# A change to a kernel

A Trainium2 kernel in Tile for eight cores. Each change is traced through the code before it is run; then its result is given, and at the end why.

## The inputs

From the reference program:

~~~python
D_MODEL = 2048
BATCH = 1
SEQ = 256
DEPTH = 1
CHUNK = 64
MEM_LEN = 256
FOX_HEADS = 8
FOX_HEAD_DIM = 128
FOX_WIDTH = FOX_HEADS * FOX_HEAD_DIM
LRU_WIDTH = 1024
LRU_BLOCKS = 8
LRU_BLOCK_DIM = LRU_WIDTH // LRU_BLOCKS
LRU_CONV = 4
LRU_C = 8.0
MEM_HEADS = 4
MEM_HEAD_DIM = 256
MEM_WIDTH = MEM_HEADS * MEM_HEAD_DIM
N_BRANCH = 3
BRANCH_WIDTH = 1024
FFN_HIDDEN = 5632
FFN_CONV = 3
Q_BLOCK = 128
EPS = 1e-6
IN_COLS = 3 * FOX_WIDTH + FOX_HEADS + 2 * LRU_WIDTH + MEM_WIDTH + N_BRANCH * D_MODEL
kernel_name = 'fox_rglru_mem_gated_hybrid'
~~~

The reference program's inputs, by name, type and shape, before any split over the cores:

~~~text
x: bfloat16 [1, 256, 2048]
mem: bfloat16 [1, 256, 2048]
g_mix: bfloat16 [1, 2048]
w_in: bfloat16 [1, 2048, 12296]
b_f: bfloat16 [1, 8]
g_q_fox: bfloat16 [1, 128]
g_k_fox: bfloat16 [1, 128]
w_lru_conv: bfloat16 [1, 4, 1024]
b_lru_conv: bfloat16 [1, 1024]
w_rg_a: bfloat16 [1, 8, 128, 128]
b_rg_a: bfloat16 [1, 8, 128]
w_rg_x: bfloat16 [1, 8, 128, 128]
b_rg_x: bfloat16 [1, 8, 128]
lru_lambda: bfloat16 [1, 1024]
g_mem: bfloat16 [1, 2048]
w_mem_kv: bfloat16 [1, 2048, 2048]
g_q_mem: bfloat16 [1, 256]
g_k_mem: bfloat16 [1, 256]
b_gate: bfloat16 [1, 3, 2048]
w_branch: bfloat16 [1, 3, 1024, 2048]
w_out: bfloat16 [1, 2048, 2048]
g_ffn: bfloat16 [1, 2048]
w_ffn_up: bfloat16 [1, 2048, 11264]
w_ffn_conv: bfloat16 [1, 3, 11264]
b_ffn_conv: bfloat16 [1, 11264]
w_ffn_down: bfloat16 [1, 5632, 2048]
~~~

## The kernel

This version passes the check below. Parts that the changes do not touch are left out, as marked.

~~~python
import concourse.bass as bass
from concourse import mybir
from concourse.libnrt import logical_to_physical_core_id
BF = mybir.dt.bfloat16
F32 = mybir.dt.float32
ACT = mybir.ActivationFunctionType
OP = mybir.AluOpType
AX = mybir.AxisListType
EPS = 1e-6
ALL = ("core_a", "core_b", "hbm")
def input_shard_spec():
    return {
        "mem": (None, ALL, None),
        "b_f": (None, ALL),
# ... lines 15 to 18 left out
        "w_rg_x": (None, ALL, None, None),
        "b_rg_x": (None, ALL, None),
        "lru_lambda": (None, ALL),
        "b_gate": (None, None, ALL),
        "w_branch": (None, None, None, ALL),
        "w_out": (None, None, ALL),
        "g_ffn": (None, ALL),
        "w_ffn_down": (None, None, ALL),
    }
def _phys(arm, r):
    base = arm.logical - arm.logical % 8
    return logical_to_physical_core_id(base + r, arm.node_id_4) % 8
# ... lines 31 to 37 stand in the diff
    with ExitStack() as es:
        P = es.enter_context(tc.sbuf_pool(name="P", bufs=1))
        W = es.enter_context(tc.sbuf_pool(name="W", bufs=2))
        PS = es.enter_context(tc.psum_pool(name="PS", bufs=4))
        def mmt(name, w=512):
            return PS.tile([128, w], F32, name=name, tag="mm", bufs=4)
        def smt(name, w=512, dt=F32):
# ... lines 45 to 51 stand in the diff
            if ph not in phases:
                ld = S.preload_act_table_set(SETS[(ph + 1) % 2])
                for i in phases.get(ph - 1, [None])[1:]:
                    tc.add_manual_dep(ld.ins, i.ins.name, NOSYNC, reason="table")
                phases[ph] = [ld]
            i = S.activation(*a, **k)
            tc.add_manual_dep(i.ins, phases[ph][0].ins.name, NOSYNC, reason="table")
            phases[ph].append(i)
            return i
        MEMT = P.tile([128, 8, 16, 32], BF, name="MEMT")
        QK = P.tile([128, 2, 256], F32, name="QK")
        VL = P.tile([128, 2, 256], F32, name="VL")
        LG = P.tile([128, 256], F32, name="LG")
        MQ = P.tile([128, 2, 128], F32, name="MQ")
        KV = P.tile([128, 2, 2, 256], F32, name="KV")
        EF = P.tile([128, 8, 256], BF, name="EF")
        EL = P.tile([128, 8, 256], BF, name="EL")
        EM = P.tile([128, 8, 2, 128], BF, name="EM")
# ... lines 70 to 72 left out
        shared = [MEMT, QK, VL, LG, MQ, KV, EF, EL, EM, *EMG, *EX, SSA]
        mview = MEMT[:].rearrange("p r k t -> p (r k t)").rearrange("p (h r f) -> p h r f", h=2, r=8)
        EH = [mview[:, 0], mview[:, 1], EM[:].rearrange("p r d q -> p r (d q)"), EMG[0][:], EMG[1][:]]
        EHM = EF[0:64]
        OUT = [EX[0][:], EX[1][:]]
        ident = P.tile([128, 128], BF, name="ident")
        id32 = P.tile([128, 128], F32, name="id32")
        ones = P.tile([128, 128], BF, name="ones")
        ones32 = P.tile([128, 128], F32, name="ones32")
        tri = W.tile([128, 256], F32, name="tri", tag="t32", bufs=8)
        msk = P.tile([128, 128], F32, name="msk")
# ... lines 84 to 89 left out
        eps_c, one_c, tiny_c = cst[:, 0:1], cst[:, 1:2], cst[:, 2:3]
        dummy = P.tile([128, 1], F32, name="dummy")
        act(1, dummy[:], one_c, ACT.Ln)
        V.memset(ones[:], 1.0)
        wz = W.tile([128, 512], BF, name="wz", tag="junk2", bufs=1)
        V.memset(wz[:], 0.0)
        V.memset(ones32[:], 1.0)
        V.memset(tri[:], 1.0)
        V.memset(msk[:], 0.0)
        V.memset(b4[:], 1.0)
        V.memset(ident[:], 0.0)
        G.affine_select(out=ident[:], in_=ident[:], pattern=[[-1, 128]], compare_op=OP.not_equal, fill=1.0, base=0, channel_multiplier=1)
        V.tensor_copy(out=id32[:], in_=ident[:])
        G.affine_select(out=b4[:], in_=b4[:], pattern=[[-4, 32], [0, 4]], compare_op=OP.is_ge, fill=0.0, base=0, channel_multiplier=1)
        G.affine_select(out=b4[:], in_=b4[:], pattern=[[4, 32], [0, 4]], compare_op=OP.is_ge, fill=0.0, base=3, channel_multiplier=-1)
        G.affine_select(out=tri[:, 0:128], in_=tri[:, 0:128], pattern=[[1, 128]], compare_op=OP.is_ge, fill=0.0, base=0, channel_multiplier=-1)
        G.affine_select(out=msk[:], in_=msk[:], pattern=[[-1, 128]], compare_op=OP.is_ge, fill=-1e30, base=0, channel_multiplier=1)
        hist, bulk, small = [], [], []
        SYNC = mybir.DependencyInfo(mybir.DependencyClass.Sync, mybir.DependencyReason.DATA)
        def wdma(dst, src, win=2):
            bulk.append((dst, src, win))
        def sdma(dst, src):
            small.append((dst, src))
        def flush(per):
            while bulk:
                dst, src, win = bulk.pop(0)
                d = nc.sync.dma_start(out=dst, in_=src)
                if len(hist) >= win:
                    tc.add_manual_dep(d.ins, hist[-win].ins.name, SYNC, reason="pace")
                hist.append(d)
                for _ in range(per):
                    if small:
                        dst, src = small.pop(0)
                        nc.sync.dma_start(out=dst, in_=src)
        def wtile(name):
            return W.tile([128, 16, 256], BF, name=name, tag="w", bufs=6)
# ... lines 126 to 129 left out
            for i in range(pieces):
                wdma(t[:, i * n:(i + 1) * n, :], r[:, i * n:(i + 1) * n, :])
            return t
        def col(w, off, n=256):
            return w[0, :, bass.ds(off, n)]
        s1 = P.tile([128, 128], BF, name="s1")
        nc.sync.dma_start(out=s1[0:16, :], in_=ins["g_mix"][0].rearrange("(r p) -> r p", p=128))
        nc.sync.dma_start(out=s1[16:32, :], in_=ins["g_mem"][0].rearrange("(r p) -> r p", p=128))
        xt = W.tile([128, 2, 2048], BF, name="xt", tag="w", bufs=6)
        xr_ = ins["x"][0].rearrange("(t p) f -> p t f", p=128)
        for i in range(4):
            nc.sync.dma_start(out=xt[:, :, i * 512:(i + 1) * 512], in_=xr_[:, :, i * 512:(i + 1) * 512])
# ... lines 142 to 153 stand in the diff
        row(16, 1, ins["g_q_fox"][:, :])
        row(17, 1, ins["g_k_fox"][:, :])
        row(15, 1, ins["lru_lambda"][:, :])
        row(8, 4, ins["w_lru_conv"][0])
        row(12, 1, ins["b_lru_conv"][:, :])
        row(13, 1, ins["b_rg_a"][0])
        row(14, 1, ins["b_rg_x"][0])
        row(0, 6, ins["b_gate"][0].rearrange("n (c p) -> (n c) p", p=128))
# ... lines 162 to 167 stand in the diff
        s3 = P.tile([128, 128], BF, name="s3")
        cw, cb = ins["w_ffn_conv"], ins["b_ffn_conv"]
        for h in range(2):
            o = pid * 704 + h * 5632
            for v in range(4):
                src = (cw[0, v:v + 1, bass.ds(o, 704)] if v < 3 else cb[:, bass.ds(o, 704)])
                sdma(s3[h * 20 + v * 5:h * 20 + v * 5 + 5, :], src[0, 0:640].rearrange("(i p) -> i p", p=128))
                sdma(s3[40 + v:41 + v, h * 64:h * 64 + 64], src[:, 640:704])
        xown = P.tile([128, 2, 256], BF, name="xown")
# ... lines 177 to 183 stand in the diff
        wbr1 = P.tile([128, 8, 256], BF, name="wbr1")
        wbr = [wbr0[:, 0:8, :], wbr0[:, 8:16, :], wbr1[:]]
        rb = ins["w_branch"][0].rearrange("n (r p) f -> p (n r) f", p=128)
        for i in range(3):
            wdma(wbr[i], rb[:, i * 8:(i + 1) * 8, :])
        wo = wload("wo", ins["w_out"][0])
        wup = P.tile([128, 16, 2, 704], BF, name="wup")
        ru = ins["w_ffn_up"]
        for c0, c1 in ((0, 384), (384, 704)):
            for h in range(2):
                for k in range(4):
                    wdma(wup[:, k * 4:(k + 1) * 4, h, c0:c1],
                         ru[0, k * 512:(k + 1) * 512, bass.ds(pid * 704 + h * 5632 + c0, c1 - c0)].rearrange("(k p) f -> p k f", p=128))
        wd = []
        rd8 = ins["w_ffn_down"][0].rearrange("(r q) f -> r q f", r=8)
        for i in range(3):
            t = wtile(f"wd{i}")
            wd.append(t)
# ... lines 202 to 207 left out
        flush(2)
# ... lines 209 to 212 left out
        def ag(dst, src, pat="R p f -> S p R f"):
            s = next(semi)
            inc = cc.remote_dma_broadcast_einops(dst[:], src, remote_sem=s, repeat=pat, local_sem=done)
            cc.wait_inc(s, inc, acquire=[dst[:]])
            sent.append((src, nc.gpsimd.remote_dma_broadcast_local_sem_inc))
        def p2p(plan, src_tile, acquire):
            s = next(semi)
            for arm in tc.SwitchCoreId([mybir.EngineType.Pool], n=128):
                rank, rid = arm.logical % 8, arm.pa.rid
                me, other = _phys(arm, rank), _phys(arm, rank ^ 1)
                tr, m = [], 0
                for (src, dst, to_me, ne) in plan(rank % 2):
                    mask = ((1 << ne) - 1) << m
                    m += ne
                    tr.append(bass.RemoteDMATransfer(dma_engine_mask=mask, srcs=[src], dsts=[
                        bass.Dst(dst, rid=rid, pnc=me if to_me else other, write_sem=s.sem)]))
                cc.remote_dma_fused(tr, local_sem=done)
            cc.wait_inc(s, 16, acquire=[t[:] for t in acquire], expected_ns=2000)
            sent.append((src_tile[:], 16))
        warm = smt("warm")
        for i in range(8):
            T.matmul(warm[:], lhsT=ones[:], rhs=wz[:], start=True, stop=True)
        g1p = tpt("g1p")
        T.transpose(g1p[:, 0:32], s1[0:32, :], ident[0:32, 0:32])
        g1 = P.tile([128, 32], F32, name="g1")
        V.tensor_copy(out=g1[:], in_=g1p[:, 0:32])
        hT = P.tile([128, 16, 256], BF, name="hT")
        ssx = P.tile([128, 2, 2], F32, name="ssx")
        for kt in range(16):
# ... lines 242 to 248 stand in the diff
                last_v = V.tensor_scalar(hT[:, kt, :], tp[:], g1[:, kt:kt + 1], None, OP.mult)
        junk = W.tile([128, 1024], BF, name="junk", tag="t64", bufs=3)
        junkv = W.tile([128, 1024], BF, name="junkv", tag="t64", bufs=3)
# ... lines 252 to 257 stand in the diff
        ssx2 = P.tile([128, 2], F32, name="ssx2")
        V.tensor_reduce(ssx2[:], ssx[:], AX.X, OP.add)
# ... lines 260 to 295 stand in the diff
        act(1, mln[:], mbp[:, 0:1], ACT.Ln, bias=eps_c, scale=1.0 / 2048)
        act(1, mln[:], mln[:], ACT.Exp, scale=-0.5)
        V.tensor_scalar(memt[:], memt[:], mln[:], None, OP.mult)
# ... lines 299 to 354 stand in the diff
        V.tensor_copy(out=g2[:], in_=g2p[:, 0:22])
        hb = P.tile([128, 8], F32, name="hb")
        V.tensor_scalar(hb[:, 0:6], g2[:, 0:6], 0.5, None, OP.mult)
        V.tensor_scalar(hb[:, 6:8], g2[:, 13:15], 0.5, None, OP.mult)
        gqs = P.tile([128, 3], F32, name="gqs")
        V.tensor_scalar(gqs[:, 0:1], g2[:, 16:17], 128.0 ** -0.5, None, OP.mult)
        V.tensor_scalar(gqs[:, 1:3], g2[:, 18:20], 1.0 / 16, None, OP.mult)
        lm = P.tile([128, 5], F32, name="lm")
        lam = g2[:, 15:16]
        V.tensor_scalar(lm[:, 0:1], lam, -1.0, None, OP.mult)
        V.tensor_tensor(lm[:, 1:2], lam, lm[:, 0:1], OP.min)
        act(1, lm[:, 2:3], lm[:, 1:2], ACT.Exp)
        act(1, lm[:, 3:4], lm[:, 2:3], ACT.Ln, bias=one_c)
        V.scalar_tensor_tensor(lm[:, 4:5], lm[:, 0:1], 0.0, lm[:, 3:4], OP.max, OP.add)
        V.tensor_scalar(lm[:, 4:5], lm[:, 4:5], 4.0, None, OP.mult)
        sq = W.tile([128, 2, 256], BF, name="sq", tag="junk2", bufs=1)
        S.activation(sq[:], QK[:], ACT.Square)
        np_ = smt("np")
        T.matmul(np_[:], lhsT=ones[:], rhs=sq[:].rearrange("p a b -> p (a b)"), start=True, stop=True)
        rs = W.tile([128, 2, 256], F32, name="rs", tag="t64", bufs=3)
        act(1, rs[:].rearrange("p a b -> p (a b)"), np_[:], ACT.Ln, bias=eps_c, scale=1.0 / 128)
        act(1, rs[:], rs[:], ACT.Exp, scale=-0.5)
# ... lines 377 to 389 stand in the diff
            pn = W.tile([128, 256], BF, name=name + "n", tag="pn", bufs=2)
            V.tensor_reduce(nm[:, 0:1], logits, AX.X, OP.max, negate=True)
            act(ph, pr[:, 0:n], logits, ACT.Exp, bias=nm[:, 0:1], accum_out=nm[:, 1:2])
# ... lines 393 to 446 stand in the diff
        hs = f32t("hs")
        V.tensor_tensor_scan(hs[:], aa[:], ux[:], 0.0, OP.mult, OP.add)
# ... lines 449 to 512 stand in the diff
            if n == 1:
                return EL[:, k, :]
            return EM[:, (k // 2) * 2:(k // 2) * 2 + 2, k % 2, :]
        for ct in range(2):
            acc = None
            for n in range(3):
                ps = mmt(f"pb{ct}{n}")
                for k in range(8):
                    T.matmul(ps[:, 0:256], lhsT=wbr[n][:, k, ct * 128:(ct + 1) * 128], rhs=brhs(n, k), start=(k == 0), stop=(k == 7))
                gt = W.tile([128, 256], F32, name=f"gt{ct}{n}", tag="t32", bufs=8)
                V.scalar_tensor_tensor(gt[:], tg[:, n * 2 + ct, :], 1.0, ps[:, 0:256], OP.add, OP.mult)
                if acc is None:
                    acc = gt
                elif n == 1:
                    V.tensor_tensor(acc[:], acc[:], gt[:], OP.add)
                else:
                    V.tensor_tensor(acc[:], acc[:], gt[:], OP.add)
                    mg = W.tile([128, 256], BF, name=f"mg{ct}", tag="b16", bufs=12)
                    V.tensor_scalar(mg[:], acc[:], 0.5, None, OP.mult)
            ag(EMG[ct], mg[:])
        px = [mmt(f"px{o}") for o in range(2)]
        for ct in range(2):
            for o in range(2):
                for R in range(8):
                    T.matmul(px[o][:, 0:256], lhsT=wo[:, 2 * R + ct, o * 128:(o + 1) * 128], rhs=EMG[ct][:, R, :],
                             start=(ct == 0 and R == 0), stop=False)
        x2T = [P.tile([128, 256], BF, name=f"x2T{o}") for o in range(2)]
        sp = smt("sp")
        for o in range(2):
            for t in range(2):
                T.matmul(px[o][:, t * 128:(t + 1) * 128], lhsT=xown[:, t, o * 128:(o + 1) * 128], rhs=ident[:], start=False, stop=(t == 1))
            xg = W.tile([128, 256], BF, name=f"xg{o}", tag="b16", bufs=12)
            V.tensor_scalar(xg[:], px[o][:, 0:256], g2[:, 6 + o:7 + o], None, OP.mult)
            ag(EX[o], xg[:])
            S.activation(x2T[o][:], px[o][:, 0:256], ACT.Copy)
            s_ = W.tile([128, 256], BF, name=f"s2q{o}", tag="s2q", bufs=2)
            S.activation(s_[:], px[o][:, 0:256], ACT.Square)
            T.matmul(sp[0:1, 0:256], lhsT=ones[:, 0:1], rhs=s_[:], start=(o == 0), stop=(o == 1))
        ssr = P.tile([1, 256], F32, name="ssr")
        V.tensor_copy(out=ssr[:], in_=sp[0:1, 0:256])
        ag(SSA, ssr[:], "R p f -> S (R p) f")
        sp2 = smt("sp2")
        T.matmul(sp2[:, 0:256], lhsT=ones32[0:8, :], rhs=SSA[:], start=True, stop=True)
# ... lines 556 to 565 stand in the diff
                return wmx[:, k, :, :].rearrange("p a b -> p (a b)")
            return wup[:, k, 0 if kind == "a" else 1, i * 128:(i + 1) * 128]
        order = [(kd, i) for i in range(5) for kd in ("a", "v")] + [("m", 5)]
        pu = {}
        last_u = [None]
        def mm_up(t, ps, half):
            for R in range(8):
                T.matmul(ps[:, 0:256], lhsT=up_w(t[0], t[1], 2 * R + half), rhs=EX[half][:, R, :],
                         start=(half == 0 and R == 0), stop=(half == 1 and R == 7))
        def evac_up(t, ps):
            kd, i = t
            if kd == "m":
                c = [g3[:, 40 + v:41 + v] for v in range(4)]
            else:
                b = 0 if kd == "a" else 20
                c = [g3[:, b + v * 5 + i:b + v * 5 + i + 1] for v in range(4)]
            z = W.tile([128, 256], F32, name=f"z{kd}{i}", tag="t32", bufs=8)
            V.tensor_tensor(z[:], ps[:, 0:256], r2[:], OP.mult)
            u = W.tile([128, 256], F32, name=f"u{kd}{i}", tag="t32", bufs=8)
            S.activation(u[:], z[:], ACT.Identity, bias=c[3], scale=c[2])
            V.scalar_tensor_tensor(u[:, 1:256], z[:, 0:255], c[1], u[:, 1:256], OP.mult, OP.add)
            last_u[0] = V.scalar_tensor_tensor(u[:, 2:256], z[:, 0:254], c[0], u[:, 2:256], OP.mult, OP.add)
            return u
        for t in order[:4]:
            pu[t] = mmt(f"pu{t[0]}{t[1]}")
            mm_up(t, pu[t], 0)
        glu = {}
        for n, t in enumerate(order):
            if n >= 4:
                pu[t] = mmt(f"pu{t[0]}{t[1]}")
# ... lines 596 to 598 left out
            if n == 3:
                for q in range(4):
                    cpy = V.tensor_copy(out=wmx[:, q * 4:(q + 1) * 4], in_=wup[:, q * 4:(q + 1) * 4, :, 640:704])
                    tc.add_manual_dep(cpy.ins, last_u[0].ins.name, NOSYNC, reason="order")
            kd, i = t
            if kd == "m":
                ga = W.tile([128, 256], F32, name="gam", tag="t32", bufs=8)
                act(6, ga[0:64, :], u[0:64, :], ACT.Gelu_apprx_tanh)
                hm = W.tile([128, 256], BF, name="hm", tag="b16", bufs=12)
                V.tensor_tensor(hm[0:64, :], ga[0:64, :], u[64:128, :], OP.mult)
                ag(EHM, hm[0:64, :])
            elif kd == "a":
                ga = W.tile([128, 256], F32, name=f"ga{i}", tag="t32", bufs=8)
                act(6, ga[:], u[:], ACT.Gelu_apprx_tanh)
                glu[i] = ga
            else:
                h = W.tile([128, 256], BF, name=f"h{i}", tag="b16", bufs=12)
                V.tensor_tensor(h[:], glu[i][:], u[:], OP.mult)
                ag(EH[i], h[:])
        po = [mmt(f"po{t}") for t in range(2)]
        for t in range(2):
            for o in range(2):
                T.matmul(po[t][:, o * 128:(o + 1) * 128], lhsT=x2T[o][:, t * 128:(t + 1) * 128], rhs=ident[:],
                         start=(o == 0), stop=False, skip_group_check=True)
        def down(t, pc):
            w, b = (wd[2], 8) if pc == 5 else (wd[pc // 2], (pc % 2) * 8)
            for R in range(8):
                if pc == 5:
                    l, r = EHM[:, R, t * 128:(t + 1) * 128], w[0:64, b + R, :]
                else:
                    l, r = EH[pc][:, R, t * 128:(t + 1) * 128], w[:, b + R, :]
                T.matmul(po[t][:, 0:256], lhsT=l, rhs=r, start=False, stop=(pc == 5 and R == 7), skip_group_check=True)
# ... lines 631 to 633 left out
        for t in range(2):
            ot = W.tile([128, 256], BF, name=f"ot{t}", tag="b16", bufs=12)
            V.tensor_copy(out=ot[:], in_=po[t][:, 0:256])
            ag(OUT[t], ot[:])
# ... lines 638 to 640 left out
~~~

## The check

Each version is built for the chip and then run in the instruction-level simulator with its race detector on. The run must end, and the outputs must be finite and agree with the reference within bounds. A version can fail by a data race, a semaphore race, a deadlock, NaN or inf, wrong values, a read of memory that it has not written, or a refusal by the build. The simulator fills memory that was never written with NaN and refuses most reads of bytes that still belong to an earlier tile. Tile gives a tile its slot at its first write; tiles of one tag take their slots in the order in which the code first writes them, while other ready work may be reordered; a deadlock over slots is found when the kernel is built.

## Change 1, to the kernel above

~~~diff
--- before.py
+++ after.py
@@ -31,7 +31,20 @@
 def kernel(tc, ins, outs):
     nc = tc.nc
     out = outs[0]
-    V, S, G, T = nc.vector, nc.scalar, nc.gpsimd, nc.tensor
+    V, S, G = nc.vector, nc.scalar, nc.gpsimd
+    NOSYNC = mybir.DependencyInfo(mybir.DependencyClass.NoSync, mybir.DependencyReason.DATA)
+    class InOrder:
+        prev = None
+        def _put(self, i):
+            if self.prev is not None:
+                tc.add_manual_dep(i.ins, self.prev.ins.name, NOSYNC, reason="order")
+            self.prev = i
+            return i
+        def matmul(self, *a, **k):
+            return self._put(nc.tensor.matmul(*a, **k))
+        def transpose(self, *a, **k):
+            return self._put(nc.tensor.transpose(*a, **k))
+    T = InOrder()
     pid = nc.sync.partition_id()
     w_in = ins["w_in"]
     from contextlib import ExitStack
@@ -45,7 +58,6 @@
             return PS.tile([128, w], dt, name=name, tag="sm", bufs=2)
         def tpt(name, w=512):
             return PS.tile([128, w], BF, name=name, tag="tp", bufs=2)
-        NOSYNC = mybir.DependencyInfo(mybir.DependencyClass.NoSync, mybir.DependencyReason.DATA)
         phases = {}
         SETS = ["natural_log_exp_and_others", "gelu_apprx_tanh_and_others"]
         def act(ph, *a, **k):
@@ -142,12 +154,10 @@
         j256 = (pid // 2) * 256
         par = pid % 2
         wA = wload("wA", col(w_in, j256 + par * 1024))
+        flush(0)
         memt = P.tile([128, 512], BF, name="memt")
         sdma(memt[:], ins["mem"][0].rearrange("t (q d) -> (t q) d", q=4))
         wff = P.tile([128, 16, 1], BF, name="wff")
-        sdma(wff[:], col(w_in, pid + 3072, 1).rearrange("(k p) f -> p k f", p=128))
-        bft = P.tile([1, 1], BF, name="bft")
-        sdma(bft[:], ins["b_f"][:, :])
         s2 = P.tile([128, 128], BF, name="s2")
         def row(r0, n, src):
             sdma(s2[r0:r0 + n, :], src)
@@ -162,6 +172,9 @@
         row(6, 2, ins["g_ffn"][0].rearrange("(c p) -> c p", p=128))
         row(18, 2, ins["g_q_mem"][0].rearrange("(c p) -> c p", p=128))
         row(20, 2, ins["g_k_mem"][0].rearrange("(c p) -> c p", p=128))
+        sdma(wff[:], col(w_in, pid + 3072, 1).rearrange("(k p) f -> p k f", p=128))
+        bft = P.tile([1, 1], BF, name="bft")
+        sdma(bft[:], ins["b_f"][:, :])
         wra = P.tile([128, 2, 128], BF, name="wra")
         sdma(wra[:, 0, :], ins["w_rg_a"][0, 0])
         sdma(wra[:, 1, :], ins["w_rg_x"][0, 0])
@@ -177,7 +190,7 @@
         sdma(xown[:], ins["x"][0, :, bass.ds(pid * 256, 256)].rearrange("(t p) f -> p t f", p=128))
         wB = wload("wB", col(w_in, j256 + par * 1032 + 2048))
         wC = wload("wC", col(w_in, j256 + par * 1024 + 4104))
-        flush(3)
+        flush(4)
         wKV = wload("wKV", col(ins["w_mem_kv"], j256 + par * 1024))
         wG = [wload(f"wG{n}", col(w_in, pid * 256 + (6152 + n * 2048))) for n in range(3)]
         wbr0 = wtile("wbr0")
@@ -242,7 +255,7 @@
             tag = ("tp", "mm", "sm", "mm")[kt % 4]
             tp = PS.tile([128, 256], BF, name=f"xtp{kt}", tag=tag, bufs=4 if tag == "mm" else 2)
             for t in range(2):
-                last_t = T.transpose(tp[:, t * 128:(t + 1) * 128], xt[:, t, kt * 128:(kt + 1) * 128], ident[:])
+                T.transpose(tp[:, t * 128:(t + 1) * 128], xt[:, t, kt * 128:(kt + 1) * 128], ident[:])
             if kt % 2:
                 last_s = S.activation(hT[:, kt, :], tp[:], ACT.Copy, scale=g1[:, kt:kt + 1])
             else:
@@ -252,6 +265,7 @@
         for i in range(2):
             q = S.activation(junk[:], xt[:, 0, i * 1024:(i + 1) * 1024], ACT.Square, accum_out=ssx[:, 0, i:i + 1])
             tc.add_manual_dep(q.ins, last_s.ins.name, NOSYNC, reason="order")
+            last_s = q
             q = V.scalar_tensor_tensor(junkv[:], xt[:, 1, i * 1024:(i + 1) * 1024], 1.0, xt[:, 1, i * 1024:(i + 1) * 1024], OP.mult, OP.mult,
                                        accum_out=ssx[:, 1, i:i + 1])
             tc.add_manual_dep(q.ins, last_v.ins.name, NOSYNC, reason="order")
@@ -260,36 +274,39 @@
         lnx = P.tile([128, 2], F32, name="lnx")
         rstdx = P.tile([128, 2], F32, name="rstdx")
         act(1, lnx[:], ssx2[:], ACT.Ln, bias=eps_c, scale=1.0 / 2048)
-        act(1, rstdx[:], lnx[:], ACT.Exp, scale=-0.5)
+        rx = act(1, rstdx[:], lnx[:], ACT.Exp, scale=-0.5)
         dg = W.tile([128, 256], F32, name="dg", tag="t32", bufs=8)
         for t in range(2):
             V.tensor_scalar(dg[:, t * 128:(t + 1) * 128], id32[:], rstdx[:, t:t + 1], None, OP.mult)
+        def block(name, w, rhs, hooks={}):
+            ps = mmt(name)
+            for u in range(32):
+                if u in hooks:
+                    hooks[u]()
+                ct, k = u // 16, u % 16
+                T.matmul(ps[:, ct * 256:(ct + 1) * 256], lhsT=w[:, k, ct * 128:(ct + 1) * 128], rhs=rhs(k),
+                         start=(k == 0), stop=(k == 15))
+            return ps
+        def hk(k):
+            return hT[:, k, :]
+        def evac(name, ps):
+            o = W.tile([128, 2, 256], F32, name=name, tag="po", bufs=4)
+            V.tensor_tensor(o[:], ps[:].rearrange("p (c t) -> p c t", c=2), rB2, OP.mult)
+            return o
+        def pair(o, dst):
+            return lambda odd: [(o[:, odd, :], dst[:, odd, :], True, 8), (o[:, 1 - odd, :], dst[:, odd, :], False, 8)]
+        pA = block("pA", wA, hk)
         rbp = smt("rbp")
         T.matmul(rbp[:, 0:256], lhsT=ones32[:], rhs=dg[:], start=True, stop=True)
         rB = P.tile([128, 256], F32, name="rB")
         V.tensor_copy(out=rB[:], in_=rbp[:, 0:256])
         rB2 = rB[:].unsqueeze(1).to_broadcast([128, 2, 256])
-        prev_pe = [last_t]
-        def after(i, prev):
-            tc.add_manual_dep(i.ins, prev[0].ins.name, NOSYNC, reason="order")
-        def proj(name, w):
-            ps = mmt(name)
-            for ct in range(2):
-                for k in range(16):
-                    m = T.matmul(ps[:, ct * 256:(ct + 1) * 256], lhsT=w[:, k, ct * 128:(ct + 1) * 128], rhs=hT[:, k, :],
-                                 start=(k == 0), stop=(k == 15))
-                    after(m, prev_pe)
-            prev_pe[0] = m
-            o = W.tile([128, 2, 256], F32, name=name + "o", tag="po", bufs=4)
-            V.tensor_tensor(o[:], ps[:].rearrange("p (c t) -> p c t", c=2), rB2, OP.mult)
-            return o
-        def pair(o, dst):
-            return lambda odd: [(o[:, odd, :], dst[:, odd, :], True, 8), (o[:, 1 - odd, :], dst[:, odd, :], False, 8)]
-        oA = proj("pA", wA)
+        oA = evac("oA", pA)
         p2p(pair(oA, QK), oA, [QK])
         msq = W.tile([128, 512], BF, name="msq", tag="junk2", bufs=1)
         mss = P.tile([128, 1], F32, name="mss")
-        S.activation(msq[:], memt[:], ACT.Square, accum_out=mss[:])
+        q = S.activation(msq[:], memt[:], ACT.Square, accum_out=mss[:])
+        tc.add_manual_dep(q.ins, rx.ins.name, NOSYNC, reason="order")
         mbp = smt("mbp")
         T.matmul(mbp[:, 0:1], lhsT=b4[:], rhs=mss[:], start=True, stop=True)
         mln = P.tile([128, 1], F32, name="mln")
@@ -299,56 +316,17 @@
         mloc = P.tile([128, 16, 32], BF, name="mloc")
         gm4 = g1[:, 16:32].rearrange("p (q j) -> p q j", q=4)
         ml4 = mloc[:].rearrange("p (q j) t -> p q j t", q=4)
-        for jb in range(4):
+        def mem_t():
             tp = tpt("mtp")
-            T.transpose(tp[:, 0:128], memt[:, jb * 128:(jb + 1) * 128], ident[:])
-            V.tensor_tensor(ml4[:, :, jb, :], tp[:, 0:128].rearrange("p (t q) -> p q t", q=4),
-                            gm4[:, :, jb:jb + 1].to_broadcast([128, 4, 32]), OP.mult)
-        ag(MEMT, mloc[:], "R p k t -> S p R k t")
-        bfp = smt("bfp")
-        for t in range(2):
-            for k in range(16):
-                T.matmul(bfp[:, t:t + 1], lhsT=hT[:, k, t * 128:(t + 1) * 128], rhs=wff[:, k, :], start=(k == 0), stop=(k == 15))
-        T.matmul(bfp[:, 2:3], lhsT=ones[0:1, :], rhs=bft[:], start=True, stop=True)
-        fz = P.tile([128, 6, 2], F32, name="fz")
-        bfb = P.tile([128, 1], F32, name="bfb")
-        V.tensor_copy(out=bfb[:], in_=bfp[:, 2:3])
-        V.tensor_tensor(fz[:, 0, :], bfp[:, 0:2], rstdx[:], OP.mult)
-        V.tensor_scalar(fz[:, 0, :], fz[:, 0, :], bfb[:], None, OP.add)
-        V.scalar_tensor_tensor(fz[:, 1, :], fz[:, 0, :], -1.0, fz[:, 0, :], OP.mult, OP.min)
-        act(1, fz[:, 2, :], fz[:, 1, :], ACT.Exp)
-        act(1, fz[:, 3, :], fz[:, 2, :], ACT.Ln, bias=one_c)
-        V.scalar_tensor_tensor(fz[:, 4, :], fz[:, 0, :], 0.0, fz[:, 3, :], OP.min, OP.subtract)
-        lfB = W.tile([128, 2, 128], F32, name="lfB", tag="t32", bufs=8)
-        V.tensor_copy(out=lfB[:], in_=fz[:, 4, :].unsqueeze(2).to_broadcast([128, 2, 128]))
-        cp = smt("cp")
-        T.matmul(cp[:, 0:256], lhsT=lfB[:, 0, :], rhs=tri[:], start=True, stop=False)
-        T.matmul(cp[:, 128:256], lhsT=lfB[:, 1, :], rhs=tri[:, 0:128], start=False, stop=True)
-        cB0 = P.tile([128, 128], F32, name="cB0")
-        cB1 = P.tile([128, 256], F32, name="cB1")
-        V.tensor_tensor(cB0[:], cp[:, 0:128], msk[:], OP.subtract)
-        V.tensor_copy(out=cB1[:, 0:128], in_=cp[:, 0:128])
-        V.tensor_tensor(cB1[:, 128:256], cp[:, 128:256], msk[:], OP.subtract)
-        oB = proj("pB", wB)
+            for jb in range(4):
+                T.transpose(tp[:, jb * 128:(jb + 1) * 128], memt[:, jb * 128:(jb + 1) * 128], ident[:])
+            for jb in range(4):
+                V.tensor_tensor(ml4[:, :, jb, :], tp[:, jb * 128:(jb + 1) * 128].rearrange("p (t q) -> p q t", q=4),
+                                gm4[:, :, jb:jb + 1].to_broadcast([128, 4, 32]), OP.mult)
+            ag(MEMT, mloc[:], "R p k t -> S p R k t")
+        pB = block("pB", wB, hk, {16: mem_t})
+        oB = evac("oB", pB)
         p2p(pair(oB, VL), oB, [VL])
-        oC = proj("pC", wC)
-        def planC(odd):
-            if not odd:
-                return [(oC[:, 0, :], LG[:], True, 8), (oC[:, 1, :], LG[:], False, 8)]
-            r = []
-            for d in range(2):
-                r.append((oC[:, d, 128:256], MQ[:, d, :], True, 4))
-                r.append((oC[:, d, 0:128], MQ[:, d, :], False, 4))
-            return r
-        p2p(planC, oC, [LG, MQ])
-        kvp = mmt("kvp")
-        for ct in range(2):
-            for k in range(16):
-                T.matmul(kvp[:, ct * 256:(ct + 1) * 256], lhsT=wKV[:, k, ct * 128:(ct + 1) * 128], rhs=MEMT[:, :, k, :],
-                         start=(k == 0), stop=(k == 15))
-        oKV = W.tile([128, 2, 256], F32, name="oKV", tag="po", bufs=4)
-        V.tensor_copy(out=oKV[:], in_=kvp[:].rearrange("p (c t) -> p c t", c=2))
-        p2p(lambda odd: [(oKV[:], KV[:, odd, :, :], True, 8), (oKV[:], KV[:, odd, :, :], False, 8)], oKV, [KV])
         g2p = tpt("g2p")
         T.transpose(g2p[:, 0:22], s2[0:22, :], ident[0:22, 0:22])
         g2 = P.tile([128, 22], F32, name="g2")
@@ -377,13 +355,31 @@
         QKn = W.tile([128, 2, 256], F32, name="QKn", tag="t64", bufs=3)
         V.scalar_tensor_tensor(QKn[:, 0, :], QK[:, 0, :], gqs[:, 0:1], rs[:, 0, :], OP.mult, OP.mult)
         V.scalar_tensor_tensor(QKn[:, 1, :], QK[:, 1, :], g2[:, 17:18], rs[:, 1, :], OP.mult, OP.mult)
-        vp = tpt("vp")
-        vTb = P.tile([128, 256], BF, name="vTb")
-        V.tensor_copy(out=vTb[:], in_=VL[:, 0, :])
-        vtok = P.tile([128, 2, 128], BF, name="vtok")
+        bfp = smt("bfp")
         for t in range(2):
-            T.transpose(vp[:, t * 128:(t + 1) * 128], vTb[:, t * 128:(t + 1) * 128], ident[:])
-        V.tensor_copy(out=vtok[:], in_=vp[:, 0:256].rearrange("p (t d) -> p t d", t=2))
+            for k in range(16):
+                T.matmul(bfp[:, t:t + 1], lhsT=hT[:, k, t * 128:(t + 1) * 128], rhs=wff[:, k, :], start=(k == 0), stop=(k == 15))
+        T.matmul(bfp[:, 2:3], lhsT=ones[0:1, :], rhs=bft[:], start=True, stop=True)
+        fz = P.tile([128, 6, 2], F32, name="fz")
+        bfb = P.tile([128, 1], F32, name="bfb")
+        V.tensor_copy(out=bfb[:], in_=bfp[:, 2:3])
+        V.tensor_tensor(fz[:, 0, :], bfp[:, 0:2], rstdx[:], OP.mult)
+        V.tensor_scalar(fz[:, 0, :], fz[:, 0, :], bfb[:], None, OP.add)
+        V.scalar_tensor_tensor(fz[:, 1, :], fz[:, 0, :], -1.0, fz[:, 0, :], OP.mult, OP.min)
+        act(1, fz[:, 2, :], fz[:, 1, :], ACT.Exp)
+        act(1, fz[:, 3, :], fz[:, 2, :], ACT.Ln, bias=one_c)
+        V.scalar_tensor_tensor(fz[:, 4, :], fz[:, 0, :], 0.0, fz[:, 3, :], OP.min, OP.subtract)
+        lfB = W.tile([128, 2, 128], F32, name="lfB", tag="t32", bufs=8)
+        V.tensor_copy(out=lfB[:], in_=fz[:, 4, :].unsqueeze(2).to_broadcast([128, 2, 128]))
+        cB0 = P.tile([128, 128], F32, name="cB0")
+        cB1 = P.tile([128, 256], F32, name="cB1")
+        def cumsum():
+            cp = smt("cp")
+            T.matmul(cp[:, 0:256], lhsT=lfB[:, 0, :], rhs=tri[:], start=True, stop=False)
+            T.matmul(cp[:, 128:256], lhsT=lfB[:, 1, :], rhs=tri[:, 0:128], start=False, stop=True)
+            V.tensor_tensor(cB0[:], cp[:, 0:128], msk[:], OP.subtract)
+            V.tensor_copy(out=cB1[:, 0:128], in_=cp[:, 0:128])
+            V.tensor_tensor(cB1[:, 128:256], cp[:, 128:256], msk[:], OP.subtract)
         def softmax(name, logits, n, ph):
             nm = P.tile([128, 3], F32, name=name + "m")
             pr = W.tile([128, 256], F32, name=name + "p", tag="t32", bufs=8)
@@ -393,54 +389,81 @@
             V.reciprocal(nm[:, 2:3], nm[:, 1:2])
             V.tensor_scalar(pn[:, 0:n], pr[:, 0:n], nm[:, 2:3], None, OP.mult)
             return pn
-        fpt = tpt("fpt", 384)
         pns = []
-        for qt in range(2):
-            n = 128 * (qt + 1)
-            lp = smt(f"lp{qt}")
-            T.matmul(lp[:, 0:n], lhsT=QKn[:, 0, qt * 128:(qt + 1) * 128], rhs=QKn[:, 1, 0:n], start=True, stop=True)
-            lg_ = W.tile([128, 256], F32, name=f"lgt{qt}", tag="t32", bufs=8)
-            V.tensor_tensor(lg_[:, 0:n], lp[:, 0:n], (cB0 if qt == 0 else cB1)[:], OP.subtract)
-            pns.append(softmax(f"sf{qt}", lg_[:, 0:n], n, 1))
-        T.transpose(fpt[:, 0:128], pns[0][:, 0:128], ident[:])
-        T.transpose(fpt[:, 128:256], pns[1][:, 0:128], ident[:])
-        T.transpose(fpt[:, 256:384], pns[1][:, 128:256], ident[:])
-        PT = P.tile([128, 384], BF, name="PT")
-        V.tensor_copy(out=PT[:], in_=fpt[:])
-        yp = smt("yp")
-        T.matmul(yp[:, 0:256], lhsT=vtok[:, 0, :], rhs=PT[:, 0:256], start=True, stop=False)
-        T.matmul(yp[:, 128:256], lhsT=vtok[:, 1, :], rhs=PT[:, 256:384], start=False, stop=True)
-        yf = P.tile([128, 256], BF, name="yf")
-        V.tensor_copy(out=yf[:], in_=yp[:, 0:256])
-        ag(EF, yf[:])
-        lx = VL[:, 1, :]
+        def fox_s():
+            for qt in range(2):
+                n = 128 * (qt + 1)
+                lp = smt(f"lp{qt}")
+                T.matmul(lp[:, 0:n], lhsT=QKn[:, 0, qt * 128:(qt + 1) * 128], rhs=QKn[:, 1, 0:n], start=True, stop=True)
+                lg_ = W.tile([128, 256], F32, name=f"lgt{qt}", tag="t32", bufs=8)
+                V.tensor_tensor(lg_[:, 0:n], lp[:, 0:n], (cB0 if qt == 0 else cB1)[:], OP.subtract)
+                pns.append(softmax(f"sf{qt}", lg_[:, 0:n], n, 1))
+        pC = block("pC", wC, hk, {12: cumsum, 20: fox_s})
+        oC = evac("oC", pC)
+        def planC(odd):
+            if not odd:
+                return [(oC[:, 0, :], LG[:], True, 8), (oC[:, 1, :], LG[:], False, 8)]
+            r = []
+            for d in range(2):
+                r.append((oC[:, d, 128:256], MQ[:, d, :], True, 4))
+                r.append((oC[:, d, 0:128], MQ[:, d, :], False, 4))
+            return r
+        p2p(planC, oC, [LG, MQ])
+        vtok = P.tile([128, 2, 128], BF, name="vtok")
         xc = W.tile([128, 256], F32, name="xc", tag="t32", bufs=8)
-        cw_ = g2[:, 8:12]
-        V.tensor_scalar(xc[:], lx, cw_[:, 3:4], g2[:, 12:13], OP.mult, OP.add)
-        for i in range(1, 4):
-            V.scalar_tensor_tensor(xc[:, i:256], lx[:, 0:256 - i], cw_[:, 3 - i:4 - i], xc[:, i:256], OP.mult, OP.add)
         xcb = P.tile([128, 256], BF, name="xcb")
-        V.tensor_copy(out=xcb[:], in_=xc[:])
-        rp = smt("rp")
-        for g in range(2):
-            T.matmul(rp[:, g * 256:(g + 1) * 256], lhsT=wra[:, g, :], rhs=xcb[:], start=True, stop=True)
         def f32t(name):
             return W.tile([128, 256], F32, name=name, tag="t32", bufs=8)
-        tr, ti, ss = f32t("tr"), f32t("ti"), f32t("ss")
-        act(2, tr[:], rp[:, 0:256], ACT.Tanh, bias=hb[:, 6:7], scale=0.5)
-        act(2, ti[:], rp[:, 256:512], ACT.Tanh, bias=hb[:, 7:8], scale=0.5)
-        V.tensor_scalar(ss[:], tr[:], 1.0, lm[:, 4:5], OP.add, OP.mult)
-        th = f32t("th")
-        act(2, th[:], ss[:], ACT.Tanh)
+        def fox_v():
+            vTb = P.tile([128, 256], BF, name="vTb")
+            V.tensor_copy(out=vTb[:], in_=VL[:, 0, :])
+            vp = tpt("vp")
+            for t in range(2):
+                T.transpose(vp[:, t * 128:(t + 1) * 128], vTb[:, t * 128:(t + 1) * 128], ident[:])
+            V.tensor_copy(out=vtok[:], in_=vp[:, 0:256].rearrange("p (t d) -> p t d", t=2))
+            lx = VL[:, 1, :]
+            cw_ = g2[:, 8:12]
+            V.tensor_scalar(xc[:], lx, cw_[:, 3:4], g2[:, 12:13], OP.mult, OP.add)
+            for i in range(1, 4):
+                V.scalar_tensor_tensor(xc[:, i:256], lx[:, 0:256 - i], cw_[:, 3 - i:4 - i], xc[:, i:256], OP.mult, OP.add)
+            V.tensor_copy(out=xcb[:], in_=xc[:])
+        PT = P.tile([128, 384], BF, name="PT")
+        def fox_p():
+            fpt = tpt("fpt", 384)
+            T.transpose(fpt[:, 0:128], pns[0][:, 0:128], ident[:])
+            T.transpose(fpt[:, 128:256], pns[1][:, 0:128], ident[:])
+            T.transpose(fpt[:, 256:384], pns[1][:, 128:256], ident[:])
+            V.tensor_copy(out=PT[:], in_=fpt[:])
+        def fox_y():
+            yp = smt("yp")
+            T.matmul(yp[:, 0:256], lhsT=vtok[:, 0, :], rhs=PT[:, 0:256], start=True, stop=False)
+            T.matmul(yp[:, 128:256], lhsT=vtok[:, 1, :], rhs=PT[:, 256:384], start=False, stop=True)
+            yf = P.tile([128, 256], BF, name="yf")
+            V.tensor_copy(out=yf[:], in_=yp[:, 0:256])
+            ag(EF, yf[:])
+        lru = {}
+        def lru_g():
+            rp = smt("rp")
+            for g in range(2):
+                T.matmul(rp[:, g * 256:(g + 1) * 256], lhsT=wra[:, g, :], rhs=xcb[:], start=True, stop=True)
+            tr, ti, ss, th, ux = [f32t(n) for n in ("tr", "ti", "ss", "th", "ux")]
+            act(2, tr[:], rp[:, 0:256], ACT.Tanh, bias=hb[:, 6:7], scale=0.5)
+            act(2, ti[:], rp[:, 256:512], ACT.Tanh, bias=hb[:, 7:8], scale=0.5)
+            V.tensor_scalar(ss[:], tr[:], 1.0, lm[:, 4:5], OP.add, OP.mult)
+            act(2, th[:], ss[:], ACT.Tanh)
+            V.scalar_tensor_tensor(ux[:], ti[:], 1.0, xc[:], OP.add, OP.mult)
+            lru.update(ss=ss, th=th, ux=ux)
+        kvp = block("kvp", wKV, lambda k: MEMT[:, :, k, :], {0: fox_v, 12: fox_p, 20: lru_g, 26: fox_y})
+        oKV = W.tile([128, 2, 256], F32, name="oKV", tag="po", bufs=4)
+        V.tensor_copy(out=oKV[:], in_=kvp[:].rearrange("p (c t) -> p c t", c=2))
+        p2p(lambda odd: [(oKV[:], KV[:, odd, :, :], True, 8), (oKV[:], KV[:, odd, :, :], False, 8)], oKV, [KV])
         gl = W.tile([128, 256], F32, name="gl", tag="t32", bufs=8)
         act(2, gl[:], LG[:], ACT.Gelu_apprx_tanh)
-        ux = f32t("ux")
-        V.scalar_tensor_tensor(ux[:], ti[:], 1.0, xc[:], OP.add, OP.mult)
-        dn, dl = f32t("dn"), f32t("dl")
-        aa = f32t("aa")
-        act(3, aa[:], ss[:], ACT.Exp, scale=-1.0)
+        ss, th, ux = lru["ss"], lru["th"], lru["ux"]
+        dn, dl, aa = f32t("dn"), f32t("dl"), f32t("aa")
         act(3, dn[:], th[:], ACT.Ln, bias=tiny_c, scale=2.0)
         act(3, dl[:], th[:], ACT.Ln, bias=one_c)
+        act(3, aa[:], ss[:], ACT.Exp, scale=-1.0)
         V.tensor_tensor(dn[:], dn[:], dl[:], OP.subtract)
         act(3, dn[:], dn[:], ACT.Exp, scale=0.5)
         V.scalar_tensor_tensor(ux[:], ux[:], 0.5, dn[:], OP.mult, OP.mult)
@@ -449,64 +472,75 @@
         yl = P.tile([128, 256], BF, name="yl")
         V.tensor_tensor(yl[:], hs[:], gl[:], OP.mult)
         ag(EL, yl[:])
-        ksq = W.tile([128, 2, 256], BF, name="ksq", tag="junk2", bufs=1)
-        S.activation(ksq[:], KV[:, 0, :, :], ACT.Square)
-        kp = smt("kp")
-        for d in range(2):
-            T.matmul(kp[:, 0:256], lhsT=ones[:], rhs=ksq[:, d, :], start=(d == 0), stop=(d == 1))
-        krs = W.tile([128, 256], F32, name="krs", tag="t64", bufs=3)
-        act(3, krs[:], kp[:, 0:256], ACT.Ln, bias=eps_c, scale=1.0 / 256)
-        act(3, krs[:], krs[:], ACT.Exp, scale=-0.5)
+        MQn = P.tile([128, 2, 128], F32, name="MQn")
         KT = W.tile([128, 2, 256], F32, name="KT", tag="t64", bufs=3)
-        for d in range(2):
-            V.scalar_tensor_tensor(KT[:, d, :], KV[:, 0, d, :], g2[:, 20 + d:21 + d], krs[:], OP.mult, OP.mult)
-        vtp = tpt("vtp")
-        vmb = P.tile([128, 2, 256], BF, name="vmb")
-        V.tensor_copy(out=vmb[:], in_=KV[:, 1, :, :])
         vmt = P.tile([128, 2, 256], BF, name="vmt")
-        for mt in range(2):
+        PTm = P.tile([128, 256], BF, name="PTm")
+        pm = []
+        def mem_q():
+            qsq = W.tile([128, 2, 128], BF, name="qsq", tag="junk2", bufs=1)
+            S.activation(qsq[:], MQ[:], ACT.Square)
+            qp = smt("qp")
             for d in range(2):
-                T.transpose(vtp[:, mt * 256 + d * 128:mt * 256 + (d + 1) * 128], vmb[:, d, mt * 128:(mt + 1) * 128], ident[:])
-        V.tensor_copy(out=vmt[:], in_=vtp[:].rearrange("p (m d) -> p m d", m=2))
-        qsq = W.tile([128, 2, 128], BF, name="qsq", tag="junk2", bufs=1)
-        S.activation(qsq[:], MQ[:], ACT.Square)
-        qp = smt("qp")
-        for d in range(2):
-            T.matmul(qp[:, 0:128], lhsT=ones[:], rhs=qsq[:, d, :], start=(d == 0), stop=(d == 1))
-        qrs = P.tile([128, 128], F32, name="qrs")
-        act(3, qrs[:], qp[:, 0:128], ACT.Ln, bias=eps_c, scale=1.0 / 256)
-        act(3, qrs[:], qrs[:], ACT.Exp, scale=-0.5)
-        MQn = P.tile([128, 2, 128], F32, name="MQn")
-        for d in range(2):
-            V.scalar_tensor_tensor(MQn[:, d, :], MQ[:, d, :], gqs[:, 1 + d:2 + d], qrs[:], OP.mult, OP.mult)
-        mp = smt("mp")
-        for d in range(2):
-            T.matmul(mp[:, 0:256], lhsT=MQn[:, d, :], rhs=KT[:, d, :], start=(d == 0), stop=(d == 1))
-        pm = softmax("sm", mp[:, 0:256], 256, 3)
-        mpt = tpt("mpt")
-        for mt in range(2):
-            T.transpose(mpt[:, mt * 128:(mt + 1) * 128], pm[:, mt * 128:(mt + 1) * 128], ident[:])
-        PTm = P.tile([128, 256], BF, name="PTm")
-        V.tensor_copy(out=PTm[:], in_=mpt[:, 0:256])
-        ymp = smt("ymp")
-        for d in range(2):
+                T.matmul(qp[:, 0:128], lhsT=ones[:], rhs=qsq[:, d, :], start=(d == 0), stop=(d == 1))
+            qrs = P.tile([128, 128], F32, name="qrs")
+            act(3, qrs[:], qp[:, 0:128], ACT.Ln, bias=eps_c, scale=1.0 / 256)
+            act(3, qrs[:], qrs[:], ACT.Exp, scale=-0.5)
+            for d in range(2):
+                V.scalar_tensor_tensor(MQn[:, d, :], MQ[:, d, :], gqs[:, 1 + d:2 + d], qrs[:], OP.mult, OP.mult)
+        def mem_k():
+            ksq = W.tile([128, 2, 256], BF, name="ksq", tag="junk2", bufs=1)
+            S.activation(ksq[:], KV[:, 0, :, :], ACT.Square)
+            kp = smt("kp")
+            for d in range(2):
+                T.matmul(kp[:, 0:256], lhsT=ones[:], rhs=ksq[:, d, :], start=(d == 0), stop=(d == 1))
+            krs = W.tile([128, 256], F32, name="krs", tag="t64", bufs=3)
+            act(3, krs[:], kp[:, 0:256], ACT.Ln, bias=eps_c, scale=1.0 / 256)
+            act(3, krs[:], krs[:], ACT.Exp, scale=-0.5)
+            for d in range(2):
+                V.scalar_tensor_tensor(KT[:, d, :], KV[:, 0, d, :], g2[:, 20 + d:21 + d], krs[:], OP.mult, OP.mult)
+        def mem_v():
+            vtp = tpt("vtp")
+            vmb = P.tile([128, 2, 256], BF, name="vmb")
+            V.tensor_copy(out=vmb[:], in_=KV[:, 1, :, :])
             for mt in range(2):
-                T.matmul(ymp[:, d * 128:(d + 1) * 128], lhsT=vmt[:, mt, d * 128:(d + 1) * 128], rhs=PTm[:, mt * 128:(mt + 1) * 128],
-                         start=(mt == 0), stop=(mt == 1))
-        ym = P.tile([128, 2, 128], BF, name="ym")
-        V.tensor_copy(out=ym[:], in_=ymp[:, 0:256].rearrange("p (d q) -> p d q", d=2))
-        ag(EM, ym[:], "R p d q -> S p R d q")
+                for d in range(2):
+                    T.transpose(vtp[:, mt * 256 + d * 128:mt * 256 + (d + 1) * 128], vmb[:, d, mt * 128:(mt + 1) * 128], ident[:])
+            V.tensor_copy(out=vmt[:], in_=vtp[:].rearrange("p (m d) -> p m d", m=2))
+        def mem_s():
+            mp = smt("mp")
+            for d in range(2):
+                T.matmul(mp[:, 0:256], lhsT=MQn[:, d, :], rhs=KT[:, d, :], start=(d == 0), stop=(d == 1))
+            pm.append(softmax("sm", mp[:, 0:256], 256, 3))
+        def mem_p():
+            mpt = tpt("mpt")
+            for mt in range(2):
+                T.transpose(mpt[:, mt * 128:(mt + 1) * 128], pm[0][:, mt * 128:(mt + 1) * 128], ident[:])
+            V.tensor_copy(out=PTm[:], in_=mpt[:, 0:256])
+        def mem_y():
+            ymp = smt("ymp")
+            for d in range(2):
+                for mt in range(2):
+                    T.matmul(ymp[:, d * 128:(d + 1) * 128], lhsT=vmt[:, mt, d * 128:(d + 1) * 128], rhs=PTm[:, mt * 128:(mt + 1) * 128],
+                             start=(mt == 0), stop=(mt == 1))
+            ym = P.tile([128, 2, 128], BF, name="ym")
+            V.tensor_copy(out=ym[:], in_=ymp[:, 0:256].rearrange("p (d q) -> p d q", d=2))
+            ag(EM, ym[:], "R p d q -> S p R d q")
         tg = P.tile([128, 6, 256], BF, name="tg")
+        hooks = [{4: mem_q, 24: mem_k}, {0: mem_v, 12: mem_s}, {0: mem_p, 8: mem_y}]
+        zs = []
         for n in range(3):
-            ps = mmt(f"pG{n}")
+            ps = block(f"pG{n}", wG[n], hk, hooks[n])
+            z = W.tile([128, 2, 256], F32, name=f"zg{n}", tag="po", bufs=4)
+            V.tensor_tensor(z[:], ps[:].rearrange("p (c t) -> p c t", c=2), rB2, OP.mult)
+            zs.append(z)
+        for n in range(3):
             for ct in range(2):
-                for k in range(16):
-                    T.matmul(ps[:, ct * 256:(ct + 1) * 256], lhsT=wG[n][:, k, ct * 128:(ct + 1) * 128], rhs=hT[:, k, :],
-                             start=(k == 0), stop=(k == 15))
-            z = W.tile([128, 2, 256], F32, name=f"zg{n}", tag="t64", bufs=3)
-            V.tensor_tensor(z[:], ps[:].rearrange("p (c t) -> p c t", c=2), rB2, OP.mult)
-            for ct in range(2):
-                act(4, tg[:, n * 2 + ct, :], z[:, ct, :], ACT.Tanh, bias=hb[:, n * 2 + ct:n * 2 + ct + 1], scale=0.5)
+                act(4, tg[:, n * 2 + ct, :], zs[n][:, ct, :], ACT.Tanh, bias=hb[:, n * 2 + ct:n * 2 + ct + 1], scale=0.5)
+        g3p = tpt("g3p")
+        T.transpose(g3p[:, 0:44], s3[0:44, :], ident[0:44, 0:44])
+        g3 = P.tile([128, 44], F32, name="g3")
+        V.tensor_copy(out=g3[:], in_=g3p[:, 0:44])
         def brhs(n, k):
             if n == 0:
                 return EF[:, k, :]
@@ -556,10 +590,6 @@
         r2 = P.tile([128, 256], F32, name="r2")
         act(5, r2[:], sp2[:, 0:256], ACT.Ln, bias=eps_c, scale=1.0 / 2048)
         act(5, r2[:], r2[:], ACT.Exp, scale=-0.5)
-        g3p = tpt("g3p")
-        T.transpose(g3p[:, 0:44], s3[0:44, :], ident[0:44, 0:44])
-        g3 = P.tile([128, 44], F32, name="g3")
-        V.tensor_copy(out=g3[:], in_=g3p[:, 0:44])
         wmx = W.tile([128, 16, 2, 64], BF, name="wmx", tag="w", bufs=6)
         def up_w(kind, i, k):
             if kind == "m":
~~~

### Trace

1. Hunks in order.
- `T` becomes an `InOrder` wrapper, which chains every PE instruction to the previous one by a NoSync edge.
- `NOSYNC` is defined earlier.
- `flush(0)` follows `wA`; the `wff` and `bft` loads move behind the rows; `flush(3)` becomes `flush(4)`.
- `last_t` is dropped and `last_s = q` is added.
- `proj` becomes `block` plus `evac`. `oA`, `oB`, `oC` and `oKV` stay on tag `po`, bufs 4.
- The mem transposes become one `tp` tile in hook `mem_t`.
- The forget gate, Fox, LRU and memory attention move into hooks (tags `sm`, `tp`, `t32`, `t64`, `junk2`).
- The gate tiles `zg0..2` move from `t64` (3) to `po` (4); their Tanh calls come after all three blocks.
- `g3p` moves earlier.

2. PE chain: can program order wait on something later? The order is xtp transposes, `pA`, `rbp`, `mbp`, `pB` with `mtp` at u=16, `g2p`, `np`, `bfp`, `pC` with `cp` at 12 and `lp0/lp1` at 20, then `kvp`. `np` needs `QK`, whose exchange needs only `oA`. `kvp` needs `MEMT`, sent inside `pB`. `lp` needs `QKn` and `cB0`, written before it. The chain alone makes no cycle.

3. `block` by hand: u=0 gives ct 0, k 0, start; u=15 stops columns 0:256; u=16 starts 256:512; u=31 stops. Does the second start spoil the first group in the same bank? The Trainium skill on PSUM says `first_mm` clears bits, not data, and the first group has ended. The hooks write other tiles, so they cannot clear this bank's bits mid-group.

4. `mem_t`: four transposes of 128 BF columns fill 512 x 2 = 1024 bytes of one `tp` tile. They do not accumulate, and each V read takes its own 128 columns. `memt` is scaled by `mln` in earlier code. This is sound.

5. PSUM tags in first-write order. `sm`: rbp, mbp, np, bfp, cp, lp0, lp1, rp, yp, qp, kp, mp, ymp, each needing the tile two back to be evacuated. `rp` needs lp0 read by `lg_`; `yp` needs lp1; `kp` needs yp copied. All those readers precede in dataflow. `tp`: mtp, g2p, vp, fpt, vtp, mpt, g3p, likewise. `mm`: pA, pB, pC, kvp, pG0..2, each read by one V instruction.

6. `t32`, eight slots: tri, dg, lfB, lgt0, sf0p, lgt1, sf1p, xc fill them. Then tr, ti, ss, th, ux, gl, dn take the first seven, all finished by fox_s. dl, aa and hs take the slots of xc, tr and ti, all already read: xc and ti last by the write of `ux`, tr by `ss` before it. Eight are live at the end (ss, th, ux, gl, dn, dl, aa, hs), which fits.

7. `junk2`, one slot: wz, msq, sq, qsq, ksq; each one's reader comes earlier on PE, or its square finished. `t64`: junk, junkv, rs, QKn, krs, KT; KT needs rs, already used. `pn`: smn takes sf0n after `fox_p`.

8. `w`, six slots: xt, wA, wB, wC, wKV, wG0, then wG1 on xt, wG2 on wA, wbr0 on wB. The blocks run in that order, so loads do not wait on later blocks.

9. ACT phases: gl is phase 2 and needs `LG`, from `planC`, sent before `kvp`. Phase 3 first calls come after all phase 2 calls; mem hooks use 3 and the gates 4. No call returns to an older phase.

10. Reads under names: `rB2` is bound before `evac("oA", pA)` runs; `g2`, `hb`, `lm` and `gqs` are written before the hooks that use them; `vtok` and `xcb` are written in `fox_v`, before `fox_y` and `lru_g`; `pm[0]` is appended before `mem_p`. `g3p` reads 44 rows of `s3`, filled by small loads queued long before.

11. `po`: first writes are oA, oB, oC, oKV, then `V.tensor_tensor(z[:], ...)` for zg0, zg1, zg2. Four slots, seven tiles. When is oA's slot given up? oA is a remote DMA source, and `sent.append((src_tile[:], 16))` stores its access pattern with a count for the one local semaphore `done`, given as `local_sem=done`. `cc.wait_inc(s, 16, acquire=...)` on the receive side counts arrivals: eight from this core and eight from the peer. It says nothing about the outgoing half having finished reading oA.

12. Which line consumes `sent`? No printed line does. The unprinted places after the gates are 596-598 (an up-projection's inner lines), 631-633 and 638-640, the tail after the last `ag(OUT[t], ot[:])`. The exact text is left out. The printed sizing bears on it, though: tag `b16` has mg0, mg1, xg0, xg1, h0..h4, hm, ot0, ot1, twelve gather sources for exactly 12 bufs, and the old `po` has exactly four exchange sources for 4 bufs. Each source had a slot of its own, with no reuse, which fits sources held until a tail walk over `sent`.

13. Follow that to the slot. oA's accessors include the tail wait on `done`, so its release follows it. zg0 needs a fifth `po` slot before its first write; none of oA, oB, oC, oKV is released. The tail wait follows the sends of `OUT`, which need `EMG`, hence `mg`, hence `tg`, hence zg0. The cycle is zg0 waits for oA's slot, oA waits for the tail, the tail waits for zg0. Waiting longer frees nothing, and the build finds slot cycles.

14. Counter-question: could the slot be released at the send's issue instead? Then zg0 would overwrite oA, and no printed wait on `done` lies between. That is the race alternative, B, and it is less likely given `sent` stores the tile itself.

15. Weighing: the PE chain, PSUM banks, `t32` and the phases close. The remaining fault is `zg0..2` sharing `po` with four still-outstanding exchange sources. The forecast is a slot deadlock at build, with a data race as the second possibility.

Verdict before the run: it deadlocks (chance of passing: 7 in 100).

### Result

The version deadlocked.

~~~text
concourse.bass_interp.DeadlockException: Deadlock detected!
Tile zg0_1256 (needed by I-1257, InstTensorTensor from kernel.py::535) is waiting for a slot of tag 'po' of pool 'W' (bufs=4); all of that tag's slots are held by oA_389, oB_575, oC_842, oKV_1048.
Tile pb01_1381 (needed by I-1382, InstMatmult from kernel.py::44) is waiting for a slot of tag 'mm' of pool 'PS' (bufs=4); all of that tag's slots are held by pG0_1203, pG1_1258, pG2_1311, pb00_1370.
If the tiles on a line above must be live at the same time, raise bufs= for their tag or give some of them another tag.
Core 0, ins I-1310, InstTensorTensor from kernel.py::535 deadlocked waiting for instruction I-1257, InstTensorTensor from kernel.py::535 to start in instruction I-1310
Core 0, ins I-1358, InstTensorTensor from kernel.py::535 deadlocked waiting for instruction I-1310, InstTensorTensor from kernel.py::535 to start in instruction I-1358
Core 0, ins I-1360, InstActivation from kernel.py::69 deadlocked waiting for instruction I-1257, InstTensorTensor from kernel.py::535 to complete in instruction I-1360
Core 0, ins I-1361, InstActivation from kernel.py::69 deadlocked waiting for instruction I-1257, InstTensorTensor from kernel.py::535 to complete in instruction I-1361
Core 0, ins I-1380, InstTensorScalarPtr from kernel.py::557 deadlocked waiting for instruction I-1360, InstActivation from kernel.py::69 to complete in instruction I-1380
Core 0, ins I-1383, InstMatmult from kernels/tile_own_1cbc
~~~

## Trying a fix

Step 13 found this fault: zg0_1256, written by I-1257, wants a po slot while oA_389, oB_575, oC_842 and oKV_1048 hold all four; the pb01_1381 line follows from it. The gates need slots outside po. The message is cut at I-1383.

~~~diff
--- before.py
+++ after.py
@@ -532,5 +532,5 @@
         for n in range(3):
             ps = block(f"pG{n}", wG[n], hk, hooks[n])
-            z = W.tile([128, 2, 256], F32, name=f"zg{n}", tag="po", bufs=4)
+            z = W.tile([128, 2, 256], F32, name=f"zg{n}", tag="t64", bufs=3)
             V.tensor_tensor(z[:], ps[:].rearrange("p (c t) -> p c t", c=2), rB2, OP.mult)
             zs.append(z)
~~~

With t64, zg0, zg1 and zg2 can follow QKn, krs and KT. Their last readers are the lp matmuls, the KT writes and mem_s in block pG1, none of which needs a gate. Three slots hold all three gates until the late Tanh calls, and no SBUF is added. The remaining risk is a race or slot wait in the reordered hooks or left-out lines that the deadlock hid; it looks small. Chance of passing: 85 in 100.

The patched version passed the check.

The run confirms that with `zg0`, `zg1` and `zg2` on `t64` nothing stays blocked; the patched version was not run on a chip. The patch cures the fault and gives up neither the hooks nor the late Tanh calls.

## Why change 1 failed

The rule is in the message: tiles that must be live together need enough `bufs` or another tag. The receive-side `cc.wait_inc` in `p2p` orders the acquired receive buffers and does not free a send's source. What keeps the sources held is likely the final drain of `sent` on `done`, in left-out lines. Before the change the gate tiles used `t64`, which left `po` to its four sources.

On a chip. The build stops while the instructions are being ordered, so no program exists and nothing reaches a chip.

The trace in hindsight. The forecast was right, and steps 11 to 13 decided it. The link in steps 12 and 13 to a tail wait on `done` rested on left-out lines; the holders fit it, but the message does not print that wait, and the pass of the patched version does not show it either.

Step 6 is false in "Eight are live at the end (ss, th, ux, gl, dn, dl, aa, hs)": when `hs` is written only `ux`, `aa`, `gl` and `hs` are still needed, four, since `ss` and `th` were last read by the phase 3 calls, `dl` by the subtraction into `dn`, and `dn` by the last write of `ux`. Step 1 is also too broad in "The forget gate, Fox, LRU and memory attention move into hooks": of the forget gate only `cumsum` is a hook, `bfp` to `lfB` stay in the main line as step 2 orders them, and the LRU's phase 3 calls and its scan stay there too. Step 2 is false in "`lp` needs `QKn` and `cB0`": the `lp` matmuls read only `QKn`, and `cB0` and `cB1` are read by the subtraction into `lg_`; the order on the PE is the same either way. The result settles step 14's doubt: the slots stayed held, so `zg0` never overwrote `oA`.

To carry over. When a tile moves to a tag whose slots hold remote-send sources, count those sources against `bufs` and ask whether anything frees them before work that depends on the new tile.
